# A change to a kernel

A Trainium2 kernel in Tile. Each change is traced through the code before it is run; then its result is given, and at the end why.

## The inputs

From the reference program:

~~~python
D_MODEL = 1024
BATCH = 1
SEQ = 512
DEPTH = 1
SSM_HEADS = 16
SSM_HEAD_DIM = 64
SSM_WIDTH = SSM_HEADS * SSM_HEAD_DIM
SSM_GROUPS = 2
SSM_STATE = 128
SSM_CONV = 4
SSM_CHUNK = 256
SSM_CONV_WIDTH = SSM_WIDTH + 2 * SSM_GROUPS * SSM_STATE
MLA_HEADS = 8
MLA_Q_RANK = 384
MLA_KV_RANK = 256
MLA_NOPE_DIM = 128
MLA_ROPE_DIM = 64
MLA_V_DIM = 128
MLA_WIDTH = MLA_HEADS * MLA_V_DIM
MIX_WIDTH = SSM_WIDTH + MLA_WIDTH
ATTN_BLOCK = 128
ROPE_THETA = 10000.0
IN_SPLITS = (SSM_WIDTH, SSM_CONV_WIDTH, SSM_HEADS, MLA_Q_RANK, MLA_KV_RANK, MLA_ROPE_DIM)
IN_WIDTH = sum(IN_SPLITS)
PEER_HEADS = 8
PEER_N_KEYS = 128
PEER_N_EXPERTS = PEER_N_KEYS ** 2
PEER_HALF_DIM = 128
PEER_TOPK = 16
PEER_TOKEN_BLOCK = 128
DEEPNORM_ALPHA = (2.0 * DEPTH) ** 0.25
DEEPNORM_BETA = (8.0 * DEPTH) ** -0.25
NORM_EPS = 1e-5
kernel_name = 'hybrid_ssd_mla_peer_block'
~~~

The reference program's inputs, by name, type and shape:

~~~text
x: float32 [1, 512, 1024]
ln_in_g: float32 [1024]
ln_in_b: float32 [1024]
w_in: float32 [1, 1024, 3280]
conv_w: float32 [1, 4, 1536]
conv_b: float32 [1, 1536]
dt_bias: float32 [1, 16]
a_log: float32 [1, 16]
d_skip: float32 [1, 16]
ssm_norm_g: float32 [1, 1024]
q_norm_g: float32 [1, 384]
w_q_b: float32 [1, 384, 1536]
kv_norm_g: float32 [1, 256]
w_kv_b: float32 [1, 256, 2048]
w_out: float32 [1, 2048, 1024]
ln_mix_g: float32 [1, 1024]
ln_mix_b: float32 [1, 1024]
w_query: float32 [1, 1024, 2048]
sub_keys: float32 [1, 8, 2, 128, 128]
u_table: float32 [1, 16384, 1024]
v_table: float32 [1, 16384, 1024]
ln_ffn_g: float32 [1, 1024]
ln_ffn_b: float32 [1, 1024]
~~~

## The kernel

This version passes the check below. Parts that the changes do not touch are left out, as marked.

~~~python
import math
from contextlib import ExitStack
import ml_dtypes
import numpy as np
import concourse.bass as bass
import concourse.tile as tile
from concourse import mybir
from concourse._compat import with_exitstack
F32 = mybir.dt.float32
F32R = mybir.dt.float32r
F16 = mybir.dt.float16
BF16 = mybir.dt.bfloat16
I32 = mybir.dt.int32
U32 = mybir.dt.uint32
AF = mybir.ActivationFunctionType
OP = mybir.AluOpType
AX = mybir.AxisListType
PSUM = bass.MemoryType.PSUM
DRAM = bass.MemoryType.DRAM
S = 512
D = 1024
NB = 4
EPS = 1e-5
ALPHA = 2.0 ** 0.25
NEG = -1.0e30
SCALE = 192.0 ** -0.5
NT = 384
UA = 64
UB = 16
UG = UA + UB
NX = NT - UG
NU = 320
ND = NU // 32
PIECES = 3
FIRST = 44
KEEP = 47
MORE = 12
REST = 8
LEAD = KEEP + MORE + REST
PRE = 88
AHEAD = 76
GAP = max(0, PRE - LEAD - 1)
UROWS = 6
RES = 3
LASTC = 120
T_U = 3.45
T_Q = 6.3
ROWS = 5
GP = 4
ENDU = 9
WV = 0.86
BESIDE = 32
BSTEP = 25
GST = (1, 3, 5, 7)
LOWA = (*range(2, 32, 2), 34)
SCB = 6
GSC = 2.0 ** 14
BIG = 1.5 * 2.0 ** 26
GG = 48 - UG // 8
C_COS, C_SIN, C_PQ, C_END = 0, 512, 1024, 1152
T_TRI, T_DK, T_RK, T_END = 0, 128, 256, 384
P_CW, P_CB, P_LG, P_LB, P_QG, P_KG, P_SG, P_END = 0, 48, 60, 68, 76, 79, 81, 89
@with_exitstack
def tile_block(ctx: ExitStack, tc: tile.TileContext, I, out):
    nc = tc.nc
    ctx.enter_context(tc.manual_schedule())
    V, A, T, G = nc.vector, nc.scalar, nc.tensor, nc.gpsimd
    opened = []
    def pool(name, bufs=1, **kw):
        p = tc.alloc_tile_pool(name=name, bufs=bufs, **kw)
        opened.append(p)
        return p
    def close(*ps):
        for p in ps:
            opened.remove(p)
            p.release()
    def mm3(ps, lh, ll, rh, rl, start, stop):
        T.matmul(ps, lh, rh, start=start, stop=False)
        T.matmul(ps, lh, rl, start=False, stop=False)
        T.matmul(ps, ll, rh, start=False, stop=stop)
    def chain(*gs):
        for g in gs:
            yield from g
    class Stream:
        def __init__(self, p, name, srcs, shape, raw=2, la=1, lo=None, bufs=None):
            self.bufs = bufs or la + 1
            self.held, self.hold, self.place, self.xr = (), None, {}, None
            self.lo = lo or (lambda n: V)
            self.p, self.name, self.srcs, self.shape, self.rawb, self.la = p, name, srcs, shape, raw, la
            self.raw, self.hi, self.w, self.nl, self.nh, self.ns, self.ha = {}, {}, {}, 0, 0, 0, 0
        def loads(self, m):
            while self.nl < min(m, len(self.srcs)):
                if self.rawb == 4 and self.nl % 4 == 3:
                    t = self.xr.tile(self.shape, F32, name=self.name + "rx", bufs=1)
                else:
                    t = self.p.tile(self.shape, F32, name=self.name + "r", bufs=3)
                t = t[:, :self.srcs[self.nl].shape[-1]]
                nc.sync.dma_start(t, self.srcs[self.nl])
                self.raw[self.nl] = t
                self.nl += 1
        def tiles(self, n, k):
            if n in self.place:
                return self.place[n][k]
            if k == 0 and self.ha and n % 4 == 3:
                return self.xp.tile(self.shape, F32R, name=self.name + "hx", bufs=1)
            p, x, nb = (self.hold, str(n), 1) if n in self.held else (self.p, "", self.bufs)
            return p.tile(self.shape, F32R, name=self.name + "hl"[k] + x, bufs=nb)
        def his(self, m):
            while self.nh < min(m, len(self.srcs)):
                n = self.nh
                self.loads(n + 1)
                r = self.raw[n]
                h = self.tiles(n, 0)[:, :r.shape[-1]]
                A.activation(h, r, AF.Copy)
                self.hi[n] = h
                self.nh += 1
        def splits(self, m):
            while self.ns < min(m, len(self.srcs)):
                n = self.ns
                self.his(n + 1 + self.ha)
                r, h = self.raw.pop(n), self.hi.pop(n)
                l = self.tiles(n, 1)[:, :r.shape[-1]]
                if beside[0]:
# ... lines 124 to 128 left out
                self.ns += 1
                if self.xr and n % 4 == 3:
                    self.rawb = 4
                self.loads(n + 1 + self.rawb)
        def get(self, n):
            self.w.pop(n - 1, None)
            self.splits(n + 1 + self.la)
            return self.w[n]
    def rsqrt(p, v, shape, tag):
        a = p.tile(shape, F32, name=tag + "a", bufs=2)
        b = p.tile(shape, F32, name=tag + "b", bufs=2)
        y = p.tile(shape, F32, name=tag + "y", bufs=2)
        V.tensor_scalar(a.bitcast(U32), v.bitcast(U32), 1, None, op0=OP.logical_shift_right)
        V.tensor_scalar(y.bitcast(U32), a.bitcast(U32), -1.0, float(0x5F3759DF), op0=OP.mult, op1=OP.add)
        for _ in range(3):
            V.scalar_tensor_tensor(a, y, -0.5, y, op0=OP.mult, op1=OP.mult)
            V.tensor_tensor(b, a, v, op=OP.mult)
            V.scalar_tensor_tensor(y, b, 1.5, y, op0=OP.add, op1=OP.mult)
        return y
    def sqrt_rs(p, v, shape, tag, eps):
        h, q, y, a = (p.tile(shape, F32, name=tag + n) for n in "hqya")
        A.activation(q, v, AF.Sqrt, bias=eps)
        V.tensor_scalar(h, v, EPS, -0.5, op0=OP.add, op1=OP.mult)
        V.reciprocal(y, q)
        V.tensor_tensor(a, y, y, op=OP.mult)
        V.tensor_tensor(a, a, h, op=OP.mult)
        V.scalar_tensor_tensor(y, a, 1.5, y, op0=OP.add, op1=OP.mult)
        return y
    def sqrt_chain(p, mv, tag, out, eps):
        h, q, a, y = (p.tile([128, 1], F32, name=tag + n) for n in "hqay")
        A.activation(q, mv[:, 1:2], AF.Sqrt, bias=eps)
        V.tensor_scalar(h, mv[:, 1:2], EPS, -0.5, op0=OP.add, op1=OP.mult)
        yield
        V.reciprocal(y, q)
        yield
        V.scalar_tensor_tensor(a, y, h, y, op0=OP.mult, op1=OP.mult)
        yield
        V.scalar_tensor_tensor(y, a, 1.5, y, op0=OP.add, op1=OP.mult)
        out.append(y)
        yield
    def norm_chain(p, mv, tag, out):
        v = [p.tile([128, 1], F32, name=tag + n, bufs=2) for n in "vhay"]
# ... lines 171 to 177 left out
        for _ in range(3):
# ... lines 179 to 181 left out
            V.scalar_tensor_tensor(y, a, 1.5, y, op0=OP.add, op1=OP.mult)
        out.append(y)
        yield
    def bn(p, t, tag):
        st = p.tile([128, 2, 6], F32, name=tag + "st", bufs=2)
        mv = p.tile([128, 2], F32, name=tag + "mv", bufs=2)
        for i in range(2):
            V.bn_stats(st[:, i], t[:, i * 512:(i + 1) * 512])
            yield
        V.bn_aggr(mv, st.rearrange("p a b -> p (a b)"))
        yield mv
    def norm_stats(p, t, tag):
        for mv in bn(p, t, tag):
            pass
        o = []
        for _ in norm_chain(p, mv, tag, o):
            pass
        return mv, o[0]
    cs2 = pool("cs2", side="right")
    C = cs2.tile([128, C_END], F32, name="C")
    PAR = cs2.tile([128, P_END], F32, name="PAR")
    HR = cs2.tile([128, 48], F32, name="HR")
    ident = cs2.tile([128, 128], F32, name="ident")
    cosT = C[:, C_COS:C_COS + 512]
    sinT = C[:, C_SIN:C_SIN + 512]
    nub = cs2.tile([128, 512], BF16, name="nub")
    def rows(t, i):
        nc.sync.dma_start(t, bass.AP(tensor=I["rows"].tensor, offset=I["rows"].offset + i * D,
                                       ap=[[0, 128], [D, 2], [1, D]]))
    def row1(t, i):
        G.dma_start(t, bass.AP(tensor=I["rows"].tensor, offset=I["rows"].offset + i * D, ap=[[0, 128], [1, D]]))
    dram = pool("dram", space=DRAM)
    xsp = dram.tile([NB, 128, D], F32, name="xsp")
    gsp = dram.tile([NT // 32, 128, 128, 32], F32, name="gsp")
    acd = dram.tile([64, 128], F32, name="acd")
    ixd = dram.tile([UB, 128], I32, name="ixd")
    hbd = dram.tile([128, UB], F32, name="hbd")
    asp = dram.tile([PRE - KEEP, 128, NU], F32, name="asp")
    wst = pool("wst")
    zx = pool("zx")
    zt = zx.tile([128, NB, D], F32, name="zt")
    xs = [zx.tile([128, NB, 512], F32, name=f"xs{e}") for e in range(2)]
    hp = pool("hp")
    HH = hp.tile([128, 8, S], F32R, name="HH")
    HL = hp.tile([128, 8, S], F32R, name="HL")
    wk = pool("wk")
    CT = wk.tile([128, T_END], F32, name="CT")
    tri = CT[:, T_TRI:T_TRI + 128]
    ntm = wk.tile([128, 128], BF16, name="ntm")
    ones = wk.tile([128, 128], F32, name="ones")
    xres = pool("xres")
    XH = xres.tile([128, NB, D], F32, name="XH")
    psA = pool("psA", bufs=4, space=PSUM)
    psB = pool("psB", bufs=4, space=PSUM)
    pa = lambda: psA.tile([128, 512], F32, name="pa")
    pb = lambda: psB.tile([128, 512], F32, name="pb")
# ... lines 238 to 257 left out
    def item():
        cnt[0] += 1
        return win.get(cnt[0] - 1)
    for b in range(NB):
        nc.sync.dma_start(XH[:, b], I["x"][b * 128:(b + 1) * 128, :])
    nc.sync.dma_start(ident, I["idn"])
    nc.sync.dma_start(PAR, I["fpar"])
    win.loads(2)
    nc.sync.dma_start(CT, I["cst1"])
    nc.sync.dma_start(C, I["cst"])
    nc.sync.dma_start(HR, bass.AP(tensor=I["hrow"].tensor, offset=I["hrow"].offset, ap=[[0, 128], [1, 48]]))
    win.loads(3)
    nc.sync.dma_start(ntm, I["cb"][:, 0:128])
    nc.sync.dma_start(nub, I["cb"][:, 512:1024])
    V.memset(ones, 1.0)
    eps = lnp.tile([128, 1], F32, name="eps")
    V.memset(eps, EPS)
    mv4 = lnp.tile([128, NB, 2], F32, name="mv4")
    w0 = lnp.tile([128, 1], F32, name="w0")
# ... lines 277 to 280 left out
    for p in range(2):
        bs = slice(2 * p, 2 * p + 2)
        for b in (2 * p, 2 * p + 1):
            st6 = lnp.tile([128, 2, 6], F32, name="st6", bufs=2)
# ... lines 285 to 287 left out
        nm = lnp.tile([128, 2], F32, name="nm", bufs=2)
# ... lines 289 to 304 left out
    for k in range(8):
        ht = lnp.tile([128, S], F32, name="ht", bufs=3)
        pl, pg = PAR[:, P_LB + k:P_LB + k + 1], PAR[:, P_LG + k:P_LG + k + 1]
        A.activation(ht, PS8[k], AF.Identity, bias=pl, scale=pg)
# ... lines 309 to 317 left out
    def proj_k(ps, hl, k):
        h, l = (z.rearrange("p (k c) -> p k c", k=8)[:, k] for z in hl)
        mm3(ps, h, l, HH[:, k], HL[:, k], k == 0, k == 7)
# ... lines 321 to 336 left out
    btok = ssd.tile([128, NB, 2, 128], F32, name="btok")
    bcT = ssd.tile([128, 4, S], F32, name="bcT")
    qlh = lat.tile([128, 3, S], F32R, name="qlh")
    qll = lat.tile([128, 3, S], F32R, name="qll")
    kvh = lat.tile([128, 2, S], F32R, name="kvh")
    kvl = lat.tile([128, 2, S], F32R, name="kvl")
    kpe = [lat.tile([128, S], F32R, name=f"kpe{i}") for i in range(2)]
    kd = wk.tile([128, S], F32, name="kd")
    def proj(i):
        if i < 2:
            return two[i]
        hl = item()
        ps = pa()
        for k in range(8):
            proj_k(ps, hl, k)
        return ps
    cu, co = {}, {}
    def conv_a(i, ps):
        c = i - 1
        u = wk.tile([128, S + 3], F32, name="cu", bufs=2)
        a = wk.tile([128, S], F32, name="ca", bufs=3)
        V.memset(u[:, 0:3], 0.0)
        A.activation(u[:, 3:], ps, AF.Copy)
        w = lambda t: PAR[:, P_CW + c * 4 + t:P_CW + c * 4 + t + 1]
        V.tensor_scalar(a, u[:, 0:S], w(0), PAR[:, P_CB + c:P_CB + c + 1], op0=OP.mult, op1=OP.add)
        for t in range(1, 4):
            V.scalar_tensor_tensor(a, u[:, t:t + S], w(t), a, op0=OP.mult, op1=OP.add)
        cu[i] = a
    def conv_b(i):
        a = cu.pop(i)
        if i <= 4:
            o = bcT[:, i - 1]
        else:
            o = wk.tile([128, S], F32, name="co", bufs=2)
        A.activation(o, a, AF.Silu)
        co[i] = o
    def conv_c(i):
        o = co.pop(i)
        if i in (3, 4):
            return
        ps = pb()
        for c in range(NB):
            T.transpose(ps[:, c * 128:(c + 1) * 128], o[:, c * 128:(c + 1) * 128], ident)
        pv = ps.rearrange("p (c t) -> p c t", c=NB)
        if i <= 2:
            A.activation(btok[:, :, i - 1, :], pv, AF.Copy)
        else:
            A.activation(xs[(i - 5) // 4][:, :, (i - 5) % 4 * 128:((i - 5) % 4 + 1) * 128], pv, AF.Copy)
    de_ = {}
    def decay_rows(n):
        if n < 8:
            t = de_[n] = ssw.tile([128, 8, 128], F32, name="de", bufs=4)
            G.dma_start(t.rearrange("p h l -> p (h l)"),
                        acd[n * 8:(n + 1) * 8].rearrange("h l -> (h l)")[None, :].to_broadcast([128, 1024]))
    dtt = ssw.tile([128, NB, 16], F32, name="dtt")
    nac = ssw.tile([128, NB, 16], F32, name="nac")
    eac = ssw.tile([128, NB, 16], F32, name="eac")
    dec_s = ssw.tile([128, NB, 16], F32, name="decs")
    cdec = ssw.tile([128, NB, 16], F32, name="cdec")
    aa = ssw.tile([128, NB, 16], F32, name="aa")
    ssq = lat.tile([128, NB, 2], F32, name="ssq")
    def dt_prep():
# ... lines 399 to 401 left out
        t = [ssw.tile([128, NB, 16], F32, name=f"dp{i}") for i in range(5)]
        nA = ssw.tile([128, 16], F32, name="nA")
# ... lines 404 to 428 left out
        acT = wk.tile([128, S + 3], F32, name="cu", bufs=2)[0:64, 0:128]
# ... lines 430 to 440 left out
        A.activation(f(eac), f(nac), AF.Exp, scale=-1.0)
# ... lines 442 to 446 left out
    def ssd_cb(c):
        sl = slice(c * 128, (c + 1) * 128)
        pc = pb()
        for e in range(2):
            T.matmul(pc[:, e * 128:(e + 1) * 128], bcT[:, e, sl], bcT[:, 2 + e, sl], start=True, stop=True)
        cbT = SD["cb"] = ssw.tile([128, 2, 128], F32, name="cbT")
        A.activation(cbT.rearrange("p a b -> p (a b)"), pc[:, :256], AF.Copy)
    def ssd_a(c, g):
        de = de_[c * 2 + g]
        for h in range(8):
            hh = g * 8 + h
            A.activation(de[:, h], de[:, h], AF.Exp, bias=nac[:, c, hh:hh + 1])
        V.tensor_tensor(de, de, SD["cb"][:, g:g + 1].to_broadcast([128, 8, 128]), op=OP.mult)
    def ssd_m(c, g):
        de = de_[c * 2 + g]
        V.tensor_tensor(de, de, ntm[:, None, :].to_broadcast([128, 8, 128]), op=OP.add)
    def ssd_x(c):
        xdt = SD["xdt"] = ssw.tile([128, D], F32, name="xdt")
        sh = [128, 8, 64]
        for g in range(2):
            hs = slice(g * 8, g * 8 + 8)
            V.tensor_tensor(hb(xdt)[:, hs], hb(xs[g][:, c]), dtt[:, c, hs, None].to_broadcast(sh), op=OP.mult)
        if c < NB - 1:
            xdw = SD["xdw"] = ssw.tile([128, D], F32, name="xdw")
            V.tensor_tensor(hb(xdw), hb(xdt), dec_s[:, c, :, None].to_broadcast([128, 16, 64]), op=OP.mult)
        for g in range(2):
            V.tensor_tensor(hb(xs[g][:, c]), hb(xs[g][:, c]),
                            HR[:, 32 + g * 8:40 + g * 8, None].to_broadcast(sh), op=OP.mult)
    def ssd_off(c):
        if c:
            for g in range(2):
                po = pb()
                T.matmul(po, bcT[:, 2 + g, c * 128:(c + 1) * 128], prev[0][:, g * 512:(g + 1) * 512],
                         start=True, stop=True)
                yo = wk.tile([128, S + 3], F32, name="cu", bufs=2)[:, :512]
                V.tensor_tensor(hb(yo), hb(po), eac[:, c, g * 8:(g + 1) * 8, None].to_broadcast([128, 8, 64]), op=OP.mult)
                V.tensor_tensor(xs[g][:, c], xs[g][:, c], yo, op=OP.add)
# ... lines 484 to 496 left out
    def ssd_s(c):
        nxt = ssw.tile([128, D], F32, name="prev", bufs=2)
        if c:
            V.tensor_tensor(hb(nxt), hb(prev[0]), cdec[:, c, :, None].to_broadcast([128, 16, 64]), op=OP.mult)
        for g in range(2):
            pS = pb()
            T.matmul(pS, btok[:, c, g], SD["xdw"][:, g * 512:(g + 1) * 512], start=True, stop=True)
            if c:
                V.tensor_tensor(nxt[:, g * 512:(g + 1) * 512], nxt[:, g * 512:(g + 1) * 512], pS, op=OP.add)
            else:
                A.activation(nxt[:, g * 512:(g + 1) * 512], pS, AF.Copy)
        prev[0] = nxt
    def gate_mul(c, e, eng):
        eng.tensor_tensor(xs[e][:, c], xs[e][:, c], zt[:, c, e * 512:(e + 1) * 512], op=OP.mult)
    def gate(c, e):
        if e == 0:
            gate_mul(c, e, V)
        t = wk.tile([128, S], F32, name="co", bufs=2) if e == 0 else ml.tile([128, S], F32, name="rp")
        A.activation(t, xs[e][:, c], AF.Square, accum_out=ssq[:, c, e:e + 1])
    def gate2():
        v = lat.tile([128, NB], F32, name="gv")
        V.tensor_tensor(v, ssq[:, :, 0], ssq[:, :, 1], op=OP.add)
        V.tensor_scalar(v, v, 1.0 / 1024, EPS, op0=OP.mult, op1=OP.add)
        a, b, rs = (lat.tile([128, NB], F32, name="rq" + i) for i in "aby")
# ... lines 521 to 532 left out
    def y_tr(k):
        e, ks = k // 4, slice(k % 4 * 128, (k % 4 + 1) * 128)
        ps = psT.tile([128, 512], F32, name="pt")
        for c in range(NB):
            T.transpose(ps[:, c * 128:(c + 1) * 128], xs[e][:, c, ks], ident)
        if k == 4:
            XL[1] = zx.tile([128, NB, 512], F32R, name="xs0")
        g = PAR[:, P_SG + k:P_SG + k + 1]
        pv = ps.rearrange("p (c t) -> p c t", c=NB)
        h = ZH[:, :, k * 128:(k + 1) * 128]
        A.activation(h, pv, AF.Copy, scale=g)
        V.scalar_tensor_tensor(XL[e][:, :, ks], pv, g, h, op0=OP.mult, op1=OP.subtract)
    def rope(pool_, px, prot, tag, bufs):
        a = pool_.tile([128, S], F32, name=tag, bufs=bufs)
        V.tensor_tensor(a, px, cosT, op=OP.mult)
        V.tensor_tensor(prot, prot, sinT, op=OP.mult)
        V.tensor_tensor(a, a, prot, op=OP.add)
        return a
    def k_rope():
        p1, p2 = pb(), pb()
        T.matmul(p1, CT[0:64, T_DK:T_DK + 128], kd[0:64], start=True, stop=True)
        T.matmul(p2, CT[0:64, T_RK:T_RK + 128], kd[0:64], start=True, stop=True)
        kr = rope(wk, p1, p2, "co", 2)
        A.activation(kpe[0], kr, AF.Copy)
        V.tensor_tensor(kpe[1], kr, kpe[0], op=OP.subtract)
# ... lines 558 to 591 left out
    def do(n):
        for f, *a in work[n]:
            f(*a)
    qraw = {}
    sqs, lrs = {}, {}
    def lat_a(i):
        m = 3 if i == 15 else 2
        ps = pb()
        for b in range(NB):
            T.matmul(ps[:, b:b + 1], sqs[i][:, b * 128:(b + 1) * 128], ones[:, 0:1], start=True, stop=True)
        v = lat.tile([128, NB], F32, name="lv", bufs=2)
        V.tensor_scalar(v, ps[:, 0:NB], 1.0 / (128 * m), EPS, op0=OP.mult, op1=OP.add)
        rs = rsqrt(lat, v, [128, NB], "ls")
        dg = wk.tile([128, S], F32, name="co", bufs=2)
        for b in range(NB):
            V.tensor_scalar(dg[:, b * 128:(b + 1) * 128], ident, rs[:, b:b + 1], None, op0=OP.mult)
        lrs[i] = dg
    def lat_b(i):
        ps = pb()
        T.matmul(ps, ones, lrs[i], start=True, stop=True)
        lo, hi, g0, oh, ol = (0, 3, P_QG, qlh, qll) if i == 15 else (3, 5, P_KG, kvh, kvl)
        for m in range(lo, hi):
            V.scalar_tensor_tensor(qraw[m], qraw[m], PAR[:, g0 + m - lo:g0 + m - lo + 1], ps,
                                   op0=OP.mult, op1=OP.mult)
            A.activation(oh[:, m - lo], qraw[m], AF.Copy)
            V.tensor_tensor(ol[:, m - lo], qraw[m], oh[:, m - lo], op=OP.subtract)
    for i in range(13, 18):
# ... lines 619 to 621 left out
        q = qraw[i - 13] = wk.tile([128, S], F32, name="qr", bufs=5)
        A.activation(q, ps, AF.Copy)
        sqs[i] = wk.tile([128, S], F32, name="ca", bufs=3)
# ... lines 625 to 656 left out
    XL = [mix.tile([128, NB, 512], F32R, name="xl"), None]
    MH = mix.tile([128, 8, S], F32R, name="MH")
    ML = mix.tile([128, 8, S], F32R, name="ML")
    def mixk(k, b):
        if k < 8:
            return ZH[:, b, k * 128:(k + 1) * 128], XL[k // 4][:, b, k % 4 * 128:(k % 4 + 1) * 128]
        return MH[:, k - 8, b * 128:(b + 1) * 128], ML[:, k - 8, b * 128:(b + 1) * 128]
# ... lines 664 to 666 left out
    pu = lambda: psU.tile([128, 512], F32, name="pu")
    ml = pool("ml", side="right")
    pp = pu
    pt3 = [ml.tile([128, 256], F32R, name=f"pt3{j}") for j in range(2)]
# ... lines 671 to 673 left out
    def evac(ps, h, l):
        A.activation(h, ps, AF.Copy)
        V.tensor_tensor(l, ps, h, op=OP.subtract)
    def pair(nm, w=S, bufs=2):
        return (ml.tile([128, w], F32R, name=nm + "h", bufs=bufs), ml.tile([128, w], F32R, name=nm + "l", bufs=bufs))
    def q_pe(p):
# ... lines 680 to 684 left out
        qx = ml.tile([128, S], F32, name="qx")
# ... lines 686 to 694 left out
        q2 = [ml.tile([128, S], F32R, name=f"q2{e}", bufs=2) for e in range(2)]
        qp = [ml.tile([128, S], F32R, name="qp" + n) for n in "hl"]
# ... lines 697 to 702 left out
    def v_proj(p):
        wh, wl = item()
        vh = ml.tile([128, NB, 256], F32R, name="vh", bufs=2)
        vl = ml.tile([128, NB, 256], F32R, name="vl", bufs=2)
# ... lines 707 to 720 left out
    pt = lambda: psT.tile([128, 512], F32, name="pt")
# ... lines 722 to 728 left out
        A.activation(QN[h][0], ps, AF.Copy, scale=SCALE)
# ... lines 730 to 739 left out
    def scores(h, qb):
        n = max(256, 128 * (qb + 1))
        qs = slice(qb * 128, (qb + 1) * 128)
        ps = psT.tile([128, 512], F32, name="pt")
# ... lines 744 to 748 left out
        mx = ml.tile([128, 1], F32, name="mx", bufs=4)
        P = ml.tile([128, n], F32, name=f"P{qb}", bufs=2)
        V.tensor_tensor_reduce(P, ps[:, :n], nub[:, 512 - n:], -1.0, 3.0e38, OP.add, OP.min, mx)
        PT[h, qb] = (P, mx)
    def p_exp(h, qb):
        P, mx = PT[h, qb]
        sm = ml.tile([128, 1], F32, name="sm", bufs=4)
        A.activation(P, P, AF.Exp, bias=mx, scale=-1.0, accum_out=sm)
        PT[h, qb] = (P, sm)
    def p_scale(h, qb):
        P, sm = PT[h, qb]
        n = 128 * (qb + 1)
        V.reciprocal(sm, sm)
        if qb > 1 and h < 7:
            A.activation(P[:, :n], P[:, :n], AF.Copy, scale=sm)
        else:
            V.tensor_scalar(P[:, :n], P[:, :n], sm, None, op0=OP.mult)
        PT[h, qb] = P
    TT = {}
    def p_tr(h, kb):
        ps = psT.tile([128, 512], F32, name="pt")
# ... lines 770 to 780 left out
    def p_v(h, kb):
        vh, vl = vv[h // 2]
        hs = slice((h % 2) * 128, (h % 2) * 128 + 128)
        if kb == 0:
            MO[h] = psO.tile([128, 512], F32, name="po")
        th, tl, q0 = TT.pop((h, kb))
        mm3(MO[h][:, q0:], vh[:, kb, hs], vl[:, kb, hs], th, tl, kb == 0, kb == 3)
        if kb == 3:
            evac(MO.pop(h), MH[:, h], ML[:, h])
    def w_out_mm(acc, b, k, hl):
        for e in range(2):
            cs = slice(e * 512, (e + 1) * 512)
            mm3(acc[b, e], *mixk(k, b), hl[0][:, cs], hl[1][:, cs], k == 0, k == 15)
    def w_out_step(acc, bl, k):
        hl = item()
        for b in bl:
            w_out_mm(acc, b, k, hl)
# ... lines 798 to 809 left out
    for st in range(39):
# ... lines 811 to 845 left out
        if st == GST[3] + 8:
            ZH = zx.tile([128, NB, D], F32R, name="zt")
# ... lines 848 to 857 left out
    px = lambda: psX.tile([128, 512], F32, name="px")
    pw = lambda: psW.tile([128, 512], F32, name="pw")
    xt = pool("xt", side="right")
    XT = xt.tile([128, 16, S], F32R, name="XT")
    XTH, XTL = XT[:, :8], XT[:, 8:]
    spare = lambda c0: XT[:, :, c0:c0 + 64].bitcast(F32)
    wide = lambda z: z.rearrange("p (a b) -> p a b", b=64)
    scl = xt.tile([128, 1], F32, name="scl")
    one = xt.tile([128, NU - NX], F32, name="one")
    V.memset(one, 1.0)
    ix3 = xt.tile([128, 128], I32, name="ix3")
    g3 = xt.tile([128, 128], F32, name="g3")
    G0 = xt.tile([128, NT // 32 - ND, 8, 32], F32, name="G0")
    lnq = pool("lnq", side="right")
    ROW = lnq.tile([128, 2, D], F32, name="ROW")
    ident = lnq.tile([128, 128], F32, name="ident")
# ... lines 874 to 876 left out
    def load_h(b):
        hres[b] = lnq.tile([128, D], F32, name="hres", bufs=3)
        nc.sync.dma_start(hres[b], xsp[b])
    def ln_mix(b, acc):
        t = lnq.tile([128, D], F32, name="xm", bufs=3)
        for e in range(2):
            cs = slice(e * 512, (e + 1) * 512)
            V.scalar_tensor_tensor(t[:, cs], hres[b][:, cs], ALPHA, acc[b, e], op0=OP.mult, op1=OP.add)
        mv, rs = norm_stats(lnq, t, "lm")
        V.scalar_tensor_tensor(t, t, mv[:, 0:1], ROW[:, 0], op0=OP.subtract, op1=OP.mult)
        V.scalar_tensor_tensor(t, t, rs, ROW[:, 1], op0=OP.mult, op1=OP.add)
        nc.sync.dma_start(xsp[b], t)
        return t
    def xt_block(b, t):
        bs = slice(b * 128, (b + 1) * 128)
        for e in range(2):
            ps = px()
            for k in range(4):
                T.transpose(ps[:, k * 128:(k + 1) * 128], t[:, (e * 4 + k) * 128:(e * 4 + k + 1) * 128], ident)
            pv_ = ps.rearrange("p (k c) -> p k c", k=4)
            oh, ol = XTH[:, e * 4:e * 4 + 4, bs], XTL[:, e * 4:e * 4 + 4, bs]
            A.activation(oh, pv_, AF.Copy)
            V.tensor_tensor(ol, pv_, oh, op=OP.subtract)
    sc, qT = {}, {}
    def w_query_fm(m):
# ... lines 902 to 911 left out
        if m < 16:
            qT[m] = rq.tile([128, S], F32, name="qT", bufs=2)
            A.activation(qT[m], ps, AF.Copy)
    def sub_scores(m):
        q = qT.pop(m)
        if m % 4 == 0 and m:
            load_sk(m // 4 + 1)
        ps = px()
        for b in range(NB):
            bs = slice(b * 128, (b + 1) * 128)
            T.matmul(ps[:, bs], q[:, bs], SK[m // 4][:, m % 4], start=True, stop=True)
        sc[m] = rq.tile([128, NB, 128], F32, name="sc", bufs=SCB)
        A.activation(sc[m].rearrange("p a b -> p (a b)"), ps, AF.Copy)
    def top16(src, w, val, idx):
# ... lines 926 to 930 left out
        for b in range(NB):
            t2.append(rt.tile([128, 128], F32, name="t2", bufs=4)[:, :w])
# ... lines 933 to 938 left out
    IJG = {}
    late_c = []
    def stage1(m):
        yield top16(sc.pop(m), 128, TV4[:, :, m], TI4[:, :, m])
        h = m // 2
        if m % 2:
            cand = rt.tile([128, NB, 88], F32, name="cand")
            for c0, a0, na, w in ((0, 0, 1, 16), (16, 1, 3, 8), (40, 4, 12, 4)):
                sh = [128, NB, na, w]
                (V if m == 15 else G).tensor_tensor(
                    cand[:, :, c0:c0 + na * w].rearrange("p h (a b) -> p h a b", a=na),
                    TV4[:, :, m - 1, a0:a0 + na, None].to_broadcast(sh),
                    TV4[:, :, m, None, 0:w].to_broadcast(sh), op=OP.add)
            late_c.append((cand, h))
        if late_c and (m % 2 == 0 or m == 15):
            cand, h = late_c.pop()
            yield (0.7 if m == 15 else 0.0) + top16(cand, 88, TS4[:, :, h], PO4[:, :, h])
    def decode(p, TS, PO, TI, ia, blocks, nb):
        f4 = lambda z: z.rearrange("p b h k -> p (b h k)")
        g4 = lambda z: z.rearrange("p b h k -> p (b h) k")
        d = p.tile([128, nb, 8, 16], F32, name="dd")
        V.tensor_tensor(g4(d), g4(TS), g4(TS)[:, :, 0:1].to_broadcast([128, nb * 8, 16]), op=OP.subtract)
        sm_ = lambda n, dt=F32: p.tile([128, nb * 128], dt, name=n)
        p3, p2, pf, b1 = sm_("p3", U32), sm_("p2", U32), sm_("pf"), sm_("b1")
        a1, af, sm = p3.bitcast(F32), p2.bitcast(F32), b1[:, :nb * 8]
        abf = p.tile([128, nb, 2, 128], F16, name="abf")
        ti = p.tile([128, 2, 8, 16, 2], F16, name="tif", bufs=2)
        pos = f4(PO)
        ab = lambda e: abf[:, :, e]
        v4 = lambda z: z.rearrange("p (b k) -> p b k", b=nb)
        V.tensor_scalar(p3, pos, 3, None, op0=OP.logical_shift_right)
        V.tensor_scalar(p2, pos, 2, None, op0=OP.logical_shift_right)
# ... lines 971 to 977 left out
        V.tensor_copy(ab(0), v4(af))
        V.tensor_tensor(a1, a1, b1, op=OP.min)
        V.tensor_scalar(b1, af, 0.0, 8.0, op0=OP.is_equal, op1=OP.mult)
        V.tensor_tensor(pf, pf, a1, op=OP.subtract)
# ... lines 982 to 986 left out
        for b in range(nb):
            o = IJG[blocks[b]] = ijp.tile([128, 3, 8, 16], F32, name="ijg", bufs=3) if b < 3 else p.tile([128, 3, 8, 16], F32, name="ijg3")
# ... lines 989 to 991 left out
        for b in (2, 0, 1, 3):
# ... lines 993 to 995 left out
            eq = p.tile([128, 16, 16, 16], F16, name="eq")
# ... lines 997 to 1002 left out
            if b != 3:
                ti = p.tile([128, 2, 8, 16, 2], F16, name="tif", bufs=2)
# ... lines 1005 to 1014 left out
            if b == 3:
                ijg = IJG.pop(3)
                f = lambda z: z.rearrange("p h k -> p (h k)")
                V.scalar_tensor_tensor(ix3, f(ijg[:, 0]), 128.0, f(ijg[:, 1]), op0=OP.mult, op1=OP.add)
                V.tensor_copy(g3, f(ijg[:, 2]))
                yield 0.5
    def stage2():
        yield from decode(rt2, TS4, PO4, TI4, iaE, (0, 1, 2, 3), 4)
    GT, UR = {}, {}
    done = []
    def ug_index(tmp):
        ijg = IJG[2]
# ... lines 1027 to 1037 left out
    def ug_fetch(n):
        if n < UG:
            UR[n] = ug.tile([128, D], F32, name="urow", bufs=UROWS)
            ap = UR["ix"][:, n:n + 1] if n < UA else UR["ixb"][:, n - UA:n - UA + 1]
            G.indirect_dma_start(out=UR[n], out_offset=None, in_=I["u"],
                                 in_offset=bass.IndirectOffsetOnAxis(ap=ap, axis=0))
    def ug_dots():
# ... lines 1045 to 1047 left out
        for n in range(UG):
            r = UR.pop(n)
            V.scalar_tensor_tensor(r, r, 1.0, UR["xp"], op0=OP.mult, op1=OP.mult,
                                   accum_out=hd[:, n:n + 1] if n < UA else hb[:, n - UA:n - UA + 1])
# ... lines 1052 to 1098 left out
    def g_head(b):
        ijg = IJG.pop(b)
        ps = pw()
        for x, e in enumerate((1, 2, 0)):
            T.transpose(ps[:, x * 128:(x + 1) * 128], ijg[:, e].rearrange("p h k -> p (h k)"), ident)
        jT = ijp.tile([128, 64, 2], F16, name="jT", bufs=2)
        gT = ijp.tile([128, 64, 2, 2], F16, name="gT")
        rT = ijp.tile([128, 8, 4, 2], F32, name="rT", bufs=2)
# ... lines 1107 to 1111 left out
    def digits():
        dT = ijp.tile([128, 2, 64, 2], F16, name="dT")
        i = GT["ps"][0][:, 2]
        x = B1.rearrange("p a b c -> p (a b c)").bitcast(F32)[:, :128].rearrange("p (k c) -> p k c", c=2)
        V.tensor_scalar(x, i, -3.5, BIG, op0=OP.add, op1=OP.add)
        V.tensor_scalar(dT[:, 0], x, -BIG, None, op0=OP.add)
        V.tensor_tensor(dT[:, 1], i, dT[:, 0], op=OP.subtract)
        GT["d"] = dT
    def g_low():
        pr, b = GT.pop("ps")
        _, gT, rT = GT[b]
        x = B1.rearrange("p a b c -> p (a b c)").bitcast(F32)[:, :64].rearrange("p (n k c) -> p n k c", n=8, c=2)
        V.scalar_tensor_tensor(gT[:, :, 1], pr[:, 1], GSC, gT[:, :, 0], op0=OP.mult, op1=OP.subtract)
        even = lambda e: gT[:, :, e].rearrange("p (n r k) c -> p n r k c", n=8, r=2)[:, :, 0]
        V.tensor_scalar(x, even(0), 1.0e-9, None, op0=OP.max)
        V.reciprocal(x, x)
        V.tensor_tensor(rT, x, even(1), op=OP.mult)
    def build_g():
        AT = gb.tile([128, 32, 16, 2], F16, name="tens")
        BT = gb.tile([128, 32, 16, 2], F16, name="units")
        def half(n):
            k0 = n % 16 * 4
            for z, it, w, e in ((AT, iotaE[:, 0:128:8], 16, 0), (B1, iotaE[:, 0:8], 8, 1)):
                b = [128, 32, w, 2]
                V.tensor_tensor(z, it[:, None].to_broadcast(b),
                                GT["d"][:, e, k0:k0 + 32, None].to_broadcast(b), op=OP.is_equal)
        def gates(n, m):
            k = slice(n % 8 * 4, n % 8 * 4 + (m - n) * 4)
            b = [128, (m - n) * 4, 2, 8, 2]
            gT = GT[n // 16][1][:, n % 16 * 4:n % 16 * 4 + (m - n) * 4]
            V.tensor_tensor(BT[:, k].rearrange("p k (e i) c -> p k e i c", e=2), B1[:, k, None].to_broadcast(b),
                            gT[:, :, :, None].to_broadcast(b), op=OP.mult)
        def hot(n):
            jT, _, rT = GT[n // 16]
            m = n % 16
            oj = gb.tile([128, 4, 128, 2], F16, name="oj", bufs=2)
# ... lines 1148 to 1150 left out
            g = ga.tile([128, 4, 16, 16, 2], F16, name="g", bufs=2)
# ... lines 1152 to 1169 left out
        for n in range(48):
            if n == BSTEP:
                next(dots)
            least[0] = 2 if n > 37 and n % 3 != 1 else 1
            b, g = divmod(n, 16)
            oj, og = nxt
            lump = 0.0
            if n < 47:
                m = n + 1
                if m % 8 == 0 or m == GG:
                    gates(m, GG if m // 8 == GG // 8 and m < GG else m // 8 * 8 + 8)
                    lump += 0.7
                nxt = hot(m)
                if m % 8 == 7 and m < 47:
                    half(m + 1)
                    lump += 1.15
            if g % 4 == 0:
                stg = gs[(n // 4 + 1) % 2].tile([128, 128, 32], F32, name="stg")
# ... lines 1188 to 1197 left out
            if g % 4 == 3:
                k = n // 4
                if k < ND:
                    done.append(min(FIRST, un[0] // 4 * 4))
                    late.append((n + 2, k, stg))
                    e = [done[k] + (128 - done[k]) * x // PIECES for x in range(PIECES + 1)]
                    stores.extend((gsp[k][:, x:y], stg[:, x:y]) for x, y in zip(e, e[1:]))
                else:
                    A.activation(G0[:, k - ND], stg[:, 0:8], AF.Copy)
                    e = [8 + 120 * x // PIECES for x in range(PIECES + 1)]
                    stores.extend((gsp[k][:, x:y], stg[:, x:y]) for x, y in zip(e, e[1:]))
            while stores:
                nc.scalar.dma_start(*stores.pop(0))
                if n < 47:
                    break
            if late and late[0][0] <= n:
                _, k, z = late.pop(0)
                acts = ALL[0][:, :done[k], k * 32:k * 32 + 32]
                V.tensor_tensor(acts, acts, z[:, :done[k]], op=OP.mult)
                lump += 0.15 + done[k] * 0.034
            if b < 2:
                if g == 9:
# ... lines 1220 to 1236 left out
    def pump(g, us):
        bal[0] = min(bal[0] + us, us)
        while bal[0] > 0:
            c = next(g, None)
            if c is None:
                bal[0] = 0.0
                return False
            bal[0] -= c
        return True
    acc = {(b, e): px() if b == 0 else pw() for b in range(3) for e in range(2)}
    for k in range(10):
        w_out_step(acc, (0, 1, 2), k)
        if k == 1:
            V.memset(scl, 1.0)
            rows(ROW, 2)
            nc.sync.dma_start(ident, I["idn"])
            for b in range(3):
                load_h(b)
# ... lines 1255 to 1257 left out
    for b in range(NB):
        for k in range(10, 16):
            w_out_mm(acc3 if b == 3 else acc, b, k, held[k])
            if k == 13 and b >= 2:
                xt_block(b - 2, xm[b - 2])
            if k == 14 and b == 3:
                xt_block(2, xm[2])
        if b < 3:
# ... lines 1266 to 1278 left out
    ALL = [aps[0].tile([128, FIRST, NU], F32, name="acts")]
    out_ = pool("aout")
    an = [0]
    ACT = {}
    sizes = (KEEP, MORE, REST)
    away = []
    prepared = [0]
    def act_tile():
        n, k = an[0] % LEAD, 0
        while n >= sum(sizes[:k + 1]):
            k += 1
        if k >= len(aps) or an[0] >= LEAD + prepared[0]:
            return None
        an[0] += 1
        if n < FIRST:
            return ALL[0][:, n]
        return aps[k].tile([128, NU], F32, name="act", bufs=sizes[k] - (0 if k else FIRST))
    def end_tile():
        while an[0] % LEAD < FIRST:
            an[0] += 1
        return act_tile().bitcast(F32R)
    def more_act(p):
        aps.append(p)
        refill()
    def refill():
        while away:
            t = act_tile()
            if t is None:
                return
            c = away.pop(0)
            G.dma_start(t, asp[c - KEEP])
            ACT[c] = t
    UO = {}
    def u_half(c, e, psum=None):
# ... lines 1313 to 1317 left out
        if e:
            del UO[c]
            t = None if away else act_tile()
            if t is not None:
                ACT[c] = t
                A.activation(t[:, :NX], ps, AF.Gelu)
                A.activation(t[:, NX:], one, AF.Copy)
            else:
                t = out_.tile([128, NU], F32, name="aout", bufs=3)
                A.activation(t[:, :NX], ps, AF.Gelu)
                A.activation(t[:, NX:], one, AF.Copy)
                nc.sync.dma_start(asp[c - KEEP], t)
                away.append(c)
    def u_chunk(c, psum=None):
        for e in range(2):
            u_half(c, e, psum)
# ... lines 1334 to 1342 left out
    ident = ijp.tile([128, 128], F32, name="ident")
    nc.sync.dma_start(ident, I["idn"])
    iotaE = ijp.tile([128, 128, 2], F16, name="iotaE")
    nc.sync.dma_start(iotaE.rearrange("p a b -> p (a b)"), I["ch"][:, 0:256])
    rt = pool("rt", side="right")
    TS4 = rt.tile([128, NB, 8, 16], F32, name="ts")
    PO4 = rt.tile([128, NB, 8, 16], U32, name="po")
    TV4 = rt.tile([128, NB, 16, 16], F32, name="tv")
    TI4 = rt.tile([128, NB, 16, 16], U32, name="ti")
    rq = pool("rq")
    SK = {}
    def load_sk(q):
        if q < 4:
            SK[q] = rq.tile([128, 4, 128], F32, name="SK", bufs=2)
            nc.sync.dma_start(SK[q].rearrange("p a b -> p (a b)"), I["skT"][:, q * 512:(q + 1) * 512])
    load_sk(0)
    load_sk(1)
    tm = [0.0, 0.0]
    least = [0]
    def step_u():
        e = len(UO)
        u_half(un[0], e)
        un[0] += e
        tm[0] += T_U / 2
        if not e and lo_on[0] is V and not beside[0]:
            tm[1] += 1.2
    un = [uc]
    def drive(fill):
        n = 0
        while True:
            if (tm[0] <= tm[1] and len(aps) == 1 or n < least[0]) and un[0] < (PRE - RES if len(aps) > 1 else AHEAD):
                step_u()
                n += 1
                continue
            c = next(fill, None)
            if c is None:
                return
            tm[1] += c
            n = 0
    fill = iter(())
    for m in range(17):
# ... lines 1384 to 1389 left out
        if m:
            fill = chain(fill, stage1(m - 1))
            tm[1] = max(tm[1], tm[0] - 3.0)
        while tm[1] < tm[0] + T_Q:
            c = next(fill, None)
            if c is None:
# ... lines 1396 to 1405 left out
    UR["ix"] = ijp.tile([128, UA], I32, name="uix")
    UR["ixb"] = ijp.tile([128, UB], I32, name="uixb")
    UR["hd"] = ijp.tile([128, UA], F32, name="uhd")
    UR["hdb"] = ijp.tile([128, UB], F32, name="uhdb")
    UR["g"] = ijp.tile([UG, 128], F32, name="ugw")
    rt2 = pool("rt2")
    iaE = rt2.tile([128, 16, 16], F16, name="iaE")
    nc.sync.dma_start(iaE.rearrange("p a b -> p (a b)"), I["ch"][:, 256:512])
    lo_on[0] = V
    close(psX)
    psG = pool("psG", space=PSUM)
    UR["xp"] = psG.tile([128, D], F32, name="xp")
# ... lines 1418 to 1421 left out
    gb.tile([128, 24], F32, name="edge")
# ... lines 1423 to 1425 left out
    UR["w"] = gb.tile([UG, 128], F32, name="uw")
    UR["m"] = gb.tile([UG, 2], F32, name="um")
    B1 = gb.tile([128, 32, 8, 2], F16, name="unit")
# ... lines 1429 to 1431 left out
    GS = [-1, 0, 0]
    def gather():
# ... lines 1434 to 1438 left out
        row = lambda s: (gp2 if s % ROWS < 3 else gp4).tile([128, D], F32, name="row", bufs=3 if s % ROWS < 3 else ROWS - 3)
        hd = gp3.tile([128, 128], F32, name="hd")
        ac = gp2.tile([128, D], F32, name="ac")
        V.tensor_scalar(wide(ac), x3, ALPHA, None, op0=OP.mult)
        R = {}
        yield 0.1
        def fetch(s):
            if s < 256:
                R[s] = row(s)
                G.indirect_dma_start(out=R[s], out_offset=None, in_=I["u"] if s < 128 else I["v"],
                                     in_offset=bass.IndirectOffsetOnAxis(ap=ix3[:, s % 128:s % 128 + 1], axis=0))
# ... lines 1450 to 1455 left out
        for s in range(256):
# ... lines 1457 to 1459 left out
            fetch(s + ROWS - 1)
            r = R.pop(s)
            if s < 128:
                V.scalar_tensor_tensor(wide(r), wide(r), 1.0, x3, op0=OP.mult, op1=OP.mult, accum_out=hd[:, s:s + 1])
# ... lines 1464 to 1481 left out
        close(gp4, gp2, gp3)
    vst = pool("vst")
    aps.append(pool("act3"))
    win.xr = pool("wsr")
    fill = gather()
    next(fill)
    gt = {}
    open_ = lambda c: sum(d <= c for d in done)
    def load_g(q):
        if 2 <= q < 32 and q not in gt:
            gt[q] = vst.tile([128, NT // 32, 4, 32], F32, name="gt", bufs=2)
            nb = open_(q * 4)
            part = lambda b0, b1: more_g.append((q, b0, b1))
            if nb < ND:
                part(ND, NT // 32)
            if nb:
                part(0, nb if nb < ND else NT // 32)
    more_g = []
    def step_g():
        if more_g:
            q, b0, b1 = more_g.pop(0)
            m = min(b1, b0 + GP)
            nc.sync.dma_start(gt[q][:, b0:m], gsp[b0:m, :, q * 4:q * 4 + 4, :].rearrange("b j i t -> j b i t"))
            if m < b1:
                more_g.insert(0, (q, m, b1))
            elif more_g and m - b0 + more_g[0][2] - more_g[0][1] <= GP:
                step_g()
    for q in range(2):
        load_g(q)
    while more_g:
        step_g()
# ... lines 1513 to 1520 left out
    va = [[psV.tile([128, 512], F32, name=f"va{b}{e}") for e in range(2)] for b in range(3)]
    PP = {}
    pend, last = [], {}
    def v_prep(c):
        load_g(c // 4)
        if c % 4 == 0:
            load_g(c // 4 + 1)
        step_g()
        a = ACT.pop(c)
        P = vst.tile([128, NT], F32, name="P", bufs=2)
        nb = open_(c)
        if nb:
            V.tensor_tensor(P[:, :nb * 32].rearrange("p (b t) -> p b t", t=32), a[:, :nb * 32].rearrange("p (b t) -> p b t", t=32),
                            gt[c // 4][:, :nb, c % 4, :], op=OP.mult)
        if nb < ND:
            A.activation(P[:, nb * 32:NU], a[:, nb * 32:], AF.Copy)
        A.activation(P[:, NU:].rearrange("p (b t) -> p b t", t=32), G0[:, :, c] if c < 8 else gt[c // 4][:, ND:, c % 4, :], AF.Copy)
        if c > 8 and c % 4 == 3:
            gt.pop(c // 4)
        prepared[0] += 1
        return P
    def v_sb(c, nm):
        if c > LASTC:
            t = end_tile()
            if nm == "Ph":
                x = end_tile()
                last[c] = x[:, 128:256]
                return ((t[:, :256], 0, 256), (x[:, :128], 256, NT))
            return ((t[:, :256], 0, 256), (last.pop(c), 256, NT))
        return ((vst.tile([128, NT], F32R, name=nm, bufs=3), 0, NT),)
    def v_hi(c, P):
        Ph = v_sb(c, "Ph")
        for t, a, b in Ph:
            A.activation(t, P[:, a:b], AF.Copy)
        pend.append((c, P, Ph))
    def v_lo():
        if pend:
            c, P, Ph = pend.pop()
            Pl = v_sb(c, "Pl")
            for (t, a, b), (h, _, _) in zip(Pl, Ph):
                V.tensor_tensor(t, P[:, a:b], h, op=OP.subtract)
            blk = lambda z: [t[:, i:i + 128] for t, a, b in z for i in range(0, b - a, 128)]
            PP[c] = (blk(Ph), blk(Pl))
    def v_mm(b, c, hl, es=(0, 1)):
        Ph, Pl = PP[c]
        h, l = hl
        for e in es:
            cs = slice(e * 512, (e + 1) * 512)
            T.matmul(va[b][e], Ph[b], h[:, cs], start=c == 0, stop=False)
            T.matmul(va[b][e], Ph[b], l[:, cs], start=False, stop=False)
        for e in es:
            cs = slice(e * 512, (e + 1) * 512)
            T.matmul(va[b][e], Pl[b], h[:, cs], start=False, stop=c == 127)
    def v_chunk(c):
        v_lo()
        P = v_prep(c + 2)
        if uc == 128:
            v_hi(c + 2, P)
        hl = item()
        if uc < 128:
            v_hi(c + 2, P)
        for b in range(3):
            v_mm(b, c, hl)
    vc = 0
    uc = un[0]
    for c in range(2):
        while uc < PRE - 1 + c:
            u_chunk(uc)
            uc += 1
            if uc > un[0] + 2:
                pump(fill, 2.3)
        v_hi(c, v_prep(c))
# ... lines 1593 to 1596 left out
    def dots_to():
        if not GS[1]:
            GS[1:] = units() - ENDU, GS[0]
        want = 253 - max(0.0, (256 - GS[2]) * (units() - ENDU) / GS[1])
        more = True
        while more and GS[0] < want:
            more = pump(fill, 0.1)
        return more
    while vc <= LASTC:
        w = 1.0
        if uc == 128 and not win.place:
            i0 = len(items) - 127 + LASTC
            xv = [XT[:, 2 * j:2 * j + 2].rearrange("p a b -> p (a b)") for j in range(8)]
            win.place = {i0 + j: (xv[2 * j], xv[2 * j + 1]) for j in range(4)}
        refill()
        if uc < 128 and vc >= GAP:
            u_chunk(uc)
            uc += 1
            w = 2.0
            if GS[0] >= 0 and more:
                more = dots_to()
        v_chunk(vc)
# ... lines 1619 to 1621 left out
        else:
            more = more and dots_to()
            if more and units() < ENDU:
                more = pump(fill, 2.6)
            if not more and fin is None:
                fin = pool("fin", side="right")
                R2 = fin.tile([128, 2, D], F32, name="R2")
                for i in range(2):
                    row1(R2[:, i], 4 + i)
                xr = [fin.tile([128, D], F32, name=f"xr{b}") for b in range(3)]
                for b in range(3):
                    G.dma_start(xr[b], xsp[b])
    held = {}
    for c in range(LASTC + 1, 128):
        v_lo()
        if c + 2 < 128:
# ... lines 1638 to 1640 left out
    def ln_out(b):
        t = xr[b]
        st = fin.tile([128, 2, 6], F32, name="fst", bufs=2)
        mv = fin.tile([128, 2], F32, name="fmv", bufs=2)
# ... lines 1645 to 1657 left out
        for i, _ in enumerate(ch):
            yield
            if b == 2 and i in (0, 1):
                cs = ce[i]
                V.scalar_tensor_tensor(t[:, cs], t[:, cs], mv[:, 0:1], R2[:, 0, cs], op0=OP.subtract, op1=OP.mult)
                yield
        rs = o[0]
        for e in range(2):
# ... lines 1666 to 1670 left out
            V.scalar_tensor_tensor(t[:, cs], t[:, cs], rs, R2[:, 1, cs], op0=OP.mult, op1=OP.add)
            (nc.scalar if b == 2 and e else nc.sync).dma_start(out[b * 128:(b + 1) * 128, cs], t[:, cs])
    A.activation(xr[2], xr[2], AF.Copy, scale=ALPHA)
    w0 = fin.tile([128, 1], F32, name="w0")
    epf = fin.tile([128, 1], F32, name="epf")
    V.memset(epf, EPS)
    A.activation(w0, xr[2][:, 0:1], AF.Square)
    A.activation(w0, w0, AF.Sqrt, bias=epf)
# ... lines 1679 to 1690 left out
def _host(inp):
# ... lines 1692 to 1717 left out
    cb[:, 0:512] = np.tile(np.where(le, 0, NEG), 4)
# ... lines 1719 to 1731 left out
    c[:, C_COS:C_COS + 512] = np.tile(np.cos(ang).T.astype(f), (4, 1))
    c[:, C_SIN:C_SIN + 512] = np.tile(np.concatenate([-np.sin(ang).T, np.sin(ang).T]).astype(f), (2, 1))
# ... lines 1734 to 1737 left out
    for p in range(4):
# ... lines 1739 to 1742 left out
        vvv = wkv[:, :, p, :, 128:].reshape(2, 128, 256).transpose(1, 0, 2).reshape(128, 512)
        parts.append(np.concatenate([t[:, 2], vvv, t[:, 0], kk[:, 0], t[:, 1], kk[:, 1]], 1))
    o["wqkv"] = np.stack(parts)
    o["wo"] = a["w_out"][0].reshape(16, 128, 1024)
# ... lines 1747 to 1754 left out
def kernel(**inputs):
    import concourse.bacc as bacc
    from concourse.bass_utils import run_bass_kernel_spmd
    arrays = _host(inputs)
    nc = bacc.Bacc("TRN2", target_bir_lowering=False, num_devices=1, dynamic_dma_scratch_size=4096)
    ins = {k: nc.dram_tensor(k, v.shape, mybir.dt.from_np(v.dtype), kind="ExternalInput").ap() for k, v in arrays.items()}
    out = nc.dram_tensor("out_0_dram", (S, D), F32, kind="ExternalOutput").ap()
    with tile.TileContext(nc) as tc:
        tile_block(tc, ins, out)
    r = run_bass_kernel_spmd(nc, [arrays], core_ids=[0])
    return r.results[0]["out_0_dram"].reshape(1, S, D)
~~~

## The check

Each version is built for the chip and then run in the instruction-level simulator with its race detector on. The run must end, and the outputs must be finite and agree with the reference within bounds. A version can fail by a data race, a semaphore race, a deadlock, NaN or inf, wrong values, a read of memory that it has not written, or a refusal by the build. The simulator fills memory that was never written with NaN and refuses most reads of bytes that still belong to an earlier tile. Tile gives a tile its slot at its first write; tiles of one tag take their slots in the order in which the code first writes them, while other ready work may be reordered; a deadlock over slots is found when the kernel is built.

## Change 1, to the kernel above

~~~diff
--- before.py
+++ after.py
@@ -35,7 +35,7 @@
 FIRST = 44
 KEEP = 47
 MORE = 12
-REST = 8
+REST = 1
 LEAD = KEEP + MORE + REST
 PRE = 88
 AHEAD = 76
@@ -46,7 +46,8 @@
 T_U = 3.45
 T_Q = 6.3
 ROWS = 5
-GP = 4
+GP = 2
+GC = 8
 ENDU = 9
 WV = 0.86
 BESIDE = 32
@@ -1198,7 +1199,7 @@
             if g % 4 == 3:
                 k = n // 4
                 if k < ND:
-                    done.append(min(FIRST, un[0] // 4 * 4))
+                    done.append(min(FIRST, un[0]) // GC * GC)
                     late.append((n + 2, k, stg))
                     e = [done[k] + (128 - done[k]) * x // PIECES for x in range(PIECES + 1)]
                     stores.extend((gsp[k][:, x:y], stg[:, x:y]) for x, y in zip(e, e[1:]))
@@ -1488,9 +1489,9 @@
     gt = {}
     open_ = lambda c: sum(d <= c for d in done)
     def load_g(q):
-        if 2 <= q < 32 and q not in gt:
-            gt[q] = vst.tile([128, NT // 32, 4, 32], F32, name="gt", bufs=2)
-            nb = open_(q * 4)
+        if 0 < q < 128 // GC and q not in gt:
+            gt[q] = vst.tile([128, NT // 32, GC, 32], F32, name="gt", bufs=2)
+            nb = open_(q * GC + GC - 1)
             part = lambda b0, b1: more_g.append((q, b0, b1))
             if nb < ND:
                 part(ND, NT // 32)
@@ -1501,15 +1502,11 @@
         if more_g:
             q, b0, b1 = more_g.pop(0)
             m = min(b1, b0 + GP)
-            nc.sync.dma_start(gt[q][:, b0:m], gsp[b0:m, :, q * 4:q * 4 + 4, :].rearrange("b j i t -> j b i t"))
+            nc.sync.dma_start(gt[q][:, b0:m], gsp[b0:m, :, q * GC:q * GC + GC, :].rearrange("b j i t -> j b i t"))
             if m < b1:
                 more_g.insert(0, (q, m, b1))
             elif more_g and m - b0 + more_g[0][2] - more_g[0][1] <= GP:
                 step_g()
-    for q in range(2):
-        load_g(q)
-    while more_g:
-        step_g()
     next(fill)
     next(fill)
     refill()
@@ -1522,25 +1519,24 @@
     PP = {}
     pend, last = [], {}
     def v_prep(c):
-        load_g(c // 4)
-        if c % 4 == 0:
-            load_g(c // 4 + 1)
+        if c % GC == 0:
+            load_g(c // GC + 1)
         step_g()
         a = ACT.pop(c)
         P = vst.tile([128, NT], F32, name="P", bufs=2)
         nb = open_(c)
         if nb:
             V.tensor_tensor(P[:, :nb * 32].rearrange("p (b t) -> p b t", t=32), a[:, :nb * 32].rearrange("p (b t) -> p b t", t=32),
-                            gt[c // 4][:, :nb, c % 4, :], op=OP.mult)
+                            gt[c // GC][:, :nb, c % GC, :], op=OP.mult)
         if nb < ND:
             A.activation(P[:, nb * 32:NU], a[:, nb * 32:], AF.Copy)
-        A.activation(P[:, NU:].rearrange("p (b t) -> p b t", t=32), G0[:, :, c] if c < 8 else gt[c // 4][:, ND:, c % 4, :], AF.Copy)
-        if c > 8 and c % 4 == 3:
-            gt.pop(c // 4)
+        A.activation(P[:, NU:].rearrange("p (b t) -> p b t", t=32), G0[:, :, c] if c < GC else gt[c // GC][:, ND:, c % GC, :], AF.Copy)
+        if c > GC and c % GC == GC - 1:
+            gt.pop(c // GC)
         prepared[0] += 1
         return P
     def v_sb(c, nm):
-        if c > LASTC:
+        if c > LASTC + 3:
             t = end_tile()
             if nm == "Ph":
                 x = end_tile()
~~~

### Trace

1. The hunks in order.
   - `REST` goes from 8 to 1. `LEAD` becomes 47+12+1 = 60 (was 67) and `GAP` = 88-60-1 = 27 (was 20). This touches the `act` tags, `asp` and the order of `u_chunk` against `v_chunk`.
   - `GP` goes from 4 to 2, and `GC = 8` is new.
   - `done` is rounded down to a multiple of 8. This touches the `gsp` store ranges and the `late` multiply on `ALL[0]`.
   - `load_g` now makes `gt` tiles `[128, 12, 8, 32]`, bufs=2, for q = 1..15, with nb from `open_(q * GC + GC - 1)`.
   - `step_g` reads eight chunks of `gsp` per block.
   - The preload loop is removed.
   - `v_prep` loads only at c % 8 == 0, indexes `gt` by 8, uses `G0` for c < 8 and pops at c % 8 == 7.
   - `v_sb` sends only c = 124..127 to `end_tile`. Chunks 121..123 go to the `Ph` and `Pl` tags in `vst`.

2. Is `asp` still indexed in range? It has PRE-KEEP = 41 rows, so only c <= 87 may spill. Before the main loop `uc` reaches 87 and then 88, and `prepared` is 2. At the head of trip vc, `refill` may take `an` up to LEAD+prepared = 62+vc. At vc=26 the limit is 88, so `an` reaches 88 and `away` is empty. At vc=27 the limit is 89, and `u_chunk(88)` takes an=88, which satisfies 88 < 89. Each later trip adds one to both sides. At vc=66, `u_chunk(127)` takes an=127 under limit 128. Nothing with c >= 88 reaches `asp[c - KEEP]`.

3. Does each ring position free in time? Chunk c always gets an=c, because `away` is first in, first out and direct allocation requires `away` to be empty. The bound `an[0] >= LEAD + prepared[0]` means chunk c-60 has been through `v_prep` before c takes its place. For n=59, k=2 and that pool has bufs=1: chunk 59 is prepared at vc=57. Chunk 119 takes the slot at vc=58, when `prepared` is 60, and 119 < 120. The single slot's last reader is already traced, so there is no slot cycle. Chunk c+2 is always present in `ACT`: at vc=58 chunk 60 is needed and it was fetched at the first refills.

4. The end tiles. After all chunks an=128, and 128 % 60 = 8 is below 44, so `end_tile` skips to 164 (164 % 60 = 44). Four chunks take 2+1 tiles each, 12 in total: an=164..175, n=44..55. Could `act_tile()` return None, making `.bitcast` fail? `prepared` is at least 125 once `v_prep(124)` has run, assuming the partly hidden tail loop keeps prep before `v_hi`, so the limit is at least 185. Positions 44..46 use the three `act` buffers of the first pool, and 47..55 use nine of twelve in the second. Their earlier owners were chunks 104..106 and 107..115, prepared by vc=113. No end tile reuses another end tile. The widths of 256 and 128..256 fit in 320.

5. Chunks 121..123 must remain live until the tail has run every block. Do three buffers suffice? `Ph`: `v_chunk(118)` writes 120, `v_chunk(119)` writes 121, `v_chunk(120)` writes 122. 123 comes in the tail's c=121 trip and takes the slot of 120, whose matmuls were traced in `v_chunk(120)`. 124 goes elsewhere, so nothing evicts 121. `Pl`: 121 is written at `v_lo` in `v_chunk(120)` over 118, 122 at tail c=121 over 119, and 123 at tail c=122 over 120. All previous owners are finished, so the fit is exactly three. One more chunk would have locked. For these, `v_sb` returns one piece (0, 384), which `blk` cuts into three blocks as in ordinary chunks. `last` is only used for c > 123, by both `Ph` and `Pl`.

6. Are all `gt` bytes written before they are read? At c=0 `load_g(1)` queues pieces, with one `step_g` per prep. With nb < 10 the parts are (10,12), one piece, and (0,nb), at most five. With nb=10 it is (0,12), six pieces. At most six steps are needed and eight preps pass (c=0..7) before c=8 reads `gt[1]`. The same holds for c=8q to 8q+7. The recursion in `step_g` needs 2+nb <= 2, so it never fires for nonzero nb. The last prep with c % 8 == 0, c=120, calls `load_g(16)`, and `q < 128 // GC` rejects it. `gt[15]` was loaded at c=112..119.

7. `gt` with two buffers: `gt[q+1]` is first written at c=8q into the slot of `gt[q-1]`, last read at c=8q-1 and popped there (c=15 pops `gt[1]`; c=7 fails `c > GC`). The reads precede the DMA in trace order, so the slot wait has no cycle on the sync queue.

8. Does nb agree between load and use? `done` entries are multiples of 8 and at most 40, so `d <= 8q` and `d <= 8q+7` select the same blocks and `open_` is constant in a group. The prefix assumption holds because `un[0]` never falls. For chunks 40..43, formerly multiplied in place, `late` now stops at `:done[k]` = 40 at most. `open_` gives 10 there, and `v_prep` multiplies all 320 columns. Each chunk-block pair is multiplied exactly once. Chunks 0..7 need nb=0, since `gt[0]` never exists. That needs `un[0]` >= 8 at the first block, and the old code needed the same because it never loaded q=0 or 1.

9. `gsp` coverage: block k is stored from `done[k]`, and the read starts at 8q >= `done[k]`. Blocks 10 and 11 are stored from 8, and the first read is at 8. `G0` holds eight chunks, matching `c < GC`. The DMA source has j, b and a contiguous run of 8*32 elements, and shapes `[128, 2, 8, 32]` match on both sides. The Trainium skill says a DMA reading what an earlier one wrote needs its completion semaphore; here `gsp` is a pool tile, so that wait is generated from the access history.

10. The removed preload: under the old condition `2 <= q`, `load_g(0)` and `load_g(1)` did nothing, so no wait or data goes with it. The removed `load_g(c // 4)` also did nothing: `2 <= q` or `q not in gt` refused it each time.

11. Weight order: `item()` must deliver u and v weights in the order that GAP=27 produces. The list is built in left-out lines. `GAP` is a derived module constant, but whether the list uses it is not visible. The `gather` pace goes through `units()`, also left out. The v-only trips before `LASTC` shrink from about 60 to 54, still with `dots_to` steering towards 253.

12. Space: `gt` grows by 2*6144 = 12288 bytes per partition and `act3` shrinks by 7*1280 = 8960, net +3328. `Ph` and `Pl` already had three buffers. Several neighbouring pools are hidden, so the total cannot be formed. A refusal remains possible.

13. Forecast: no fault is found in the printed lines. The riskiest new access is keeping 121..123 in the three-slot `Ph` and `Pl` tags, closed by `if c > LASTC + 3`, which stops the tag at three live chunks. Remaining doubt is the 3328 bytes of growth and the hidden item order. The version should pass.

Verdict before the run: it passes the check (chance of passing: 77 in 100).

### Result

The version passed the check. It also gave the right result on a Trainium2 chip.

## Why change 1 passed

A near version produced NaN or inf:

~~~text
NonfiniteError: gsp_68 has 16384 nan elements, 25%
~~~

From that version to this one:

~~~diff
--- before.py
+++ after.py
@@ -1200,5 +1200,5 @@
                 k = n // 4
                 if k < ND:
-                    done.append(min(FIRST, un[0] // 4 * 4))
+                    done.append(min(FIRST, un[0]) // GC * GC)
                     late.append((n + 2, k, stg))
                     e = [done[k] + (128 - done[k]) * x // PIECES for x in range(PIECES + 1)]
~~~

The place most easily broken is the boundary between chunks multiplied in place and chunks read back from `gsp`. Block k is stored only from `done[k]`: `stores.extend((gsp[k][:, x:y], stg[:, x:y]) ...)`. `load_g` counts a block as open by the last chunk of its group, `open_(q * GC + GC - 1)`, and `step_g` then reads all eight chunks of it. `done.append(min(FIRST, un[0]) // GC * GC)` makes every boundary a multiple of 8, so an open block was stored from 8q or earlier, and `v_prep`'s `open_(c)` gives the same count throughout a group.

The near version rounded to 4 and capped at `FIRST` = 44, which is not a multiple of 8. A boundary such as 44 makes 44 <= 47 count the block as open for q = 5, although chunks 40..43 were never stored. The message fits: one piece reads 2 * 128 * 8 * 32 = 65536 elements, and one block's missing half group is 128 * 4 * 32 = 16384, exactly 25%. So likely one block of the pair had a boundary of 4 modulo 8; which block and group is not printed. The old kernel was safe with multiples of 4 because its groups were 4 chunks. The rule comes from the code, and the NaN fill from the check.

The trace in hindsight. The forecast was right. Step 8 decided it: `done` entries are multiples of 8, so `d <= 8q` and `d <= 8q+7` select the same blocks. Step 9 adds that the read starts at 8q >= `done[k]`. The near run fails exactly where that is lost, though step 13 ranked the three-slot `Ph` and `Pl` tags as the riskier place. Recounted: 62+26 = 88, end tiles 164..175, 54 v-only trips, six `gt` pieces at most against eight preps, and 12288-8960 = 3328 bytes. The pass settles the doubts of steps 11 and 12, item order and space, which rested on left-out lines, as well as step 4's assumption about the tail loop.

To carry over. When a change enlarges the group in which a DRAM scratch tensor is read back, check that every partial-store boundary, including a cap such as `FIRST`, is rounded to the new group size, so that no group is counted as open while its first chunks were never stored.
